# Fewer, larger loads for bias, output weights and keys; reordered last feed-forward column; PSUM-seeded tail and refactored final norm of the sample sequence

A Trainium2 kernel in Tile, reviewed for correctness before it was run.

## The reference

~~~python
import math
import jax, jax.numpy as jnp
from jax import lax
import numpy as np
D_MODEL = 1024
BATCH = 1
SEQ = 512
DEPTH = 1
DEC_BATCH = 1
DEC_SEQ = 1024
PAST_LEN = 128
MIX_WIDTH = D_MODEL
HEAD_DIM = 64
N_HEADS = 8
N_KV = 2
GROUP = N_HEADS // N_KV
ATTN_WIDTH = N_HEADS * HEAD_DIM
CONV_CH = MIX_WIDTH - ATTN_WIDTH
CONV_K = 31
WINDOW = 128
BLOCK = 128
N_BUCKETS = 32
MAX_DISTANCE = 128
D_FF = 2816
FFN_CONV_K = 3
PROJ_WIDTH = ATTN_WIDTH + 2 * N_KV * HEAD_DIM + 2 * CONV_CH
EPS = 1e-6
NEG = -1e30
kernel_name = "hybrid_bidir_window_gqa_conformer_convffn"
def _rmsnorm(x, g):
    x32 = x.astype(jnp.float32)
    y = x32 * lax.rsqrt(jnp.mean(x32 * x32, axis=-1, keepdims=True) + EPS)
    return (y * g.astype(jnp.float32)).astype(x.dtype)
def _layernorm(x, g, b):
    x32 = x.astype(jnp.float32)
    mu = jnp.mean(x32, axis=-1, keepdims=True)
    xc = x32 - mu
    y = xc * lax.rsqrt(jnp.mean(xc * xc, axis=-1, keepdims=True) + EPS)
    return (y * g.astype(jnp.float32) + b.astype(jnp.float32)).astype(x.dtype)
def _dwconv(x, w, b):
    k = w.shape[0]
    pad = (k - 1) // 2
    y = lax.conv_general_dilated(
        x, w[:, None, :].astype(x.dtype), window_strides=(1,), padding=[(pad, pad)],
        dimension_numbers=("NWC", "WIO", "NWC"), feature_group_count=x.shape[-1])
    return y + b.astype(x.dtype)
def _t5_buckets(rel):
    nb = N_BUCKETS // 2
    ret = (rel > 0).astype(jnp.int32) * nb
    n = jnp.abs(rel)
    max_exact = nb // 2
    nf = jnp.maximum(n, 1).astype(jnp.float32)
    large = max_exact + (jnp.log(nf / max_exact) / math.log(MAX_DISTANCE / max_exact)
                         * (nb - max_exact)).astype(jnp.int32)
    large = jnp.minimum(large, nb - 1)
    return ret + jnp.where(n < max_exact, n, large)
def _band_bias(rel_bias):
    qi = jnp.arange(BLOCK, dtype=jnp.int32)[:, None]
    kj = jnp.arange(3 * BLOCK, dtype=jnp.int32)[None, :] - BLOCK
    rel = kj - qi
    vals = rel_bias.astype(jnp.float32)[_t5_buckets(rel)]
    vals = jnp.transpose(vals, (2, 0, 1)).reshape(N_KV, GROUP, BLOCK, 3 * BLOCK)
    band = jnp.abs(rel) <= WINDOW
    return vals, band
def _band_blocks(t, nb):
    b = t.shape[0]
    tp = jnp.pad(t, ((0, 0), (BLOCK, BLOCK), (0, 0), (0, 0))).reshape(b, nb + 2, BLOCK, N_KV, HEAD_DIM)
    return jnp.concatenate([tp[:, :-2], tp[:, 1:-1], tp[:, 2:]], axis=2)
def _window_attn(q, k, v, bias, band, sink):
    b, s, _ = q.shape
    nb = s // BLOCK
    qb = q.reshape(b, nb, BLOCK, N_KV, GROUP, HEAD_DIM)
    kb = _band_blocks(k.reshape(b, s, N_KV, HEAD_DIM), nb)
    vb = _band_blocks(v.reshape(b, s, N_KV, HEAD_DIM), nb)
    kpos = jnp.arange(nb)[:, None] * BLOCK + jnp.arange(3 * BLOCK)[None, :] - BLOCK
    kvalid = (kpos >= 0) & (kpos < s)
    mask = band[None] & kvalid[:, None, :]
    sc = jnp.einsum("bnqhgd,bnkhd->bnhgqk", qb, kb,
                    preferred_element_type=jnp.float32) * (HEAD_DIM ** -0.5)
    sc = sc + bias[None, None]
    sc = jnp.where(mask[None, :, None, None], sc, NEG)
    sk = sink.astype(jnp.float32).reshape(N_KV, GROUP, 1, 1)
    m = jnp.maximum(jnp.max(sc, axis=-1, keepdims=True), sk)
    p = jnp.exp(sc - m)
    denom = jnp.sum(p, axis=-1, keepdims=True) + jnp.exp(sk - m)
    p = (p / denom).astype(v.dtype)
    o = jnp.einsum("bnhgqk,bnkhd->bnqhgd", p, vb)
    return o.reshape(b, s, ATTN_WIDTH)
def _trunk(x, bias, band, norm_attn_g, w_in, attn_sink, conv_dw_w, conv_dw_b, conv_ln_g,
           conv_ln_b, w_out, norm_ffn_g, w_up, ffn_dw_w, ffn_dw_b, w_down, norm_final_g):
    kv_w = N_KV * HEAD_DIM
    for l in range(DEPTH):
        h = _rmsnorm(x, norm_attn_g[l])
        z = h @ w_in[l]
        q = z[..., :ATTN_WIDTH]
        k = z[..., ATTN_WIDTH:ATTN_WIDTH + kv_w]
        v = z[..., ATTN_WIDTH + kv_w:ATTN_WIDTH + 2 * kv_w]
        c0 = ATTN_WIDTH + 2 * kv_w
        ca = z[..., c0:c0 + CONV_CH]
        cb = z[..., c0 + CONV_CH:]
        a_out = _window_attn(q, k, v, bias, band, attn_sink[l])
        c = ca * jax.nn.sigmoid(cb)
        c = _dwconv(c, conv_dw_w[l], conv_dw_b[l])
        c = jax.nn.silu(_layernorm(c, conv_ln_g[l], conv_ln_b[l]))
        x = x + jnp.concatenate([a_out, c], axis=-1) @ w_out[l]
        h = _rmsnorm(x, norm_ffn_g[l])
        u = _dwconv(h @ w_up[l], ffn_dw_w[l], ffn_dw_b[l])
        x = x + (jax.nn.silu(u[..., :D_FF]) * u[..., D_FF:]) @ w_down[l]
    return _rmsnorm(x, norm_final_g)
def setup_inputs(seed: int = 0) -> dict:
    key = jax.random.key(seed)
    ks = jax.random.split(key, 20)
    f32 = jnp.float32
    nrm = lambda k, shape, scale: jax.random.normal(k, shape, f32) * scale
    return {
        "x_prompt": nrm(ks[0], (BATCH, SEQ, D_MODEL), 1.0),
        "x_sample": nrm(ks[1], (DEC_BATCH, DEC_SEQ, D_MODEL), 1.0),
        "rel_bias": nrm(ks[2], (N_BUCKETS, N_HEADS), 0.5),
        "norm_attn_g": 1.0 + nrm(ks[3], (DEPTH, D_MODEL), 0.02),
        "w_in": nrm(ks[4], (DEPTH, D_MODEL, PROJ_WIDTH), D_MODEL ** -0.5),
        "attn_sink": nrm(ks[5], (DEPTH, N_HEADS), 0.5),
        "conv_dw_w": nrm(ks[6], (DEPTH, CONV_K, CONV_CH), CONV_K ** -0.5),
        "conv_dw_b": nrm(ks[7], (DEPTH, CONV_CH), 0.02),
        "conv_ln_g": 1.0 + nrm(ks[8], (DEPTH, CONV_CH), 0.02),
        "conv_ln_b": nrm(ks[9], (DEPTH, CONV_CH), 0.02),
        "w_out": nrm(ks[10], (DEPTH, MIX_WIDTH, D_MODEL), MIX_WIDTH ** -0.5),
        "norm_ffn_g": 1.0 + nrm(ks[11], (DEPTH, D_MODEL), 0.02),
        "w_up": nrm(ks[12], (DEPTH, D_MODEL, 2 * D_FF), D_MODEL ** -0.5),
        "ffn_dw_w": nrm(ks[13], (DEPTH, FFN_CONV_K, 2 * D_FF), FFN_CONV_K ** -0.5),
        "ffn_dw_b": nrm(ks[14], (DEPTH, 2 * D_FF), 0.02),
        "w_down": nrm(ks[15], (DEPTH, D_FF, D_MODEL), D_FF ** -0.5),
        "norm_final_g": 1.0 + nrm(ks[16], (D_MODEL,), 0.02),
    }
def reference(x_prompt, x_sample, rel_bias, norm_attn_g, w_in, attn_sink, conv_dw_w, conv_dw_b,
              conv_ln_g, conv_ln_b, w_out, norm_ffn_g, w_up, ffn_dw_w, ffn_dw_b, w_down,
              norm_final_g):
    bias, band = _band_bias(rel_bias)
    y_prompt = _trunk(x_prompt, bias, band, norm_attn_g, w_in, attn_sink, conv_dw_w, conv_dw_b,
                      conv_ln_g, conv_ln_b, w_out, norm_ffn_g, w_up, ffn_dw_w, ffn_dw_b, w_down,
                      norm_final_g)
    y_sample = _trunk(x_sample, bias, band, norm_attn_g, w_in, attn_sink, conv_dw_w, conv_dw_b,
                      conv_ln_g, conv_ln_b, w_out, norm_ffn_g, w_up, ffn_dw_w, ffn_dw_b, w_down,
                      norm_final_g)
    return (y_prompt, y_sample)
_drawn_inputs = setup_inputs
def setup_inputs(seed=0):
    import zlib
    import numpy as np
    out = dict(_drawn_inputs(seed))
    spreads = {}
    factors = {'norm_attn_g': 5.847,
     'attn_sink': 8.0,
     'conv_dw_b': 13.579,
     'conv_ln_g': 20.672,
     'conv_ln_b': 20.55,
     'norm_ffn_g': 10.892,
     'ffn_dw_b': 11.234,
     'norm_final_g': 23.557}
    for name, (base, spread) in spreads.items():
        noise = np.random.default_rng([zlib.crc32(name.encode()), seed]).standard_normal(out[name].shape)
        drawn = base * np.exp(spread * noise) if base else spread * noise
        out[name] = __import__('jax').numpy.asarray(drawn.astype(out[name].dtype))
    for name, factor in factors.items():
        out[name] = (out[name] * factor).astype(out[name].dtype)
    return out
~~~

## The kernel before

This version passed the check below.

Parts that the change does not touch are left out, as marked.

~~~python
from collections import deque
from contextlib import ExitStack
import concourse.bass as bass
import concourse.tile as tile
from concourse import mybir
from concourse._compat import with_exitstack
from concourse.masks import make_identity
F32 = mybir.dt.float32
F32R = mybir.dt.float32r
BF16 = mybir.dt.bfloat16
AF = mybir.ActivationFunctionType
ALU = mybir.AluOpType
P = 128
D = 1024
KC = D // P
NT = 512
HD = 64
NH = 8
NKV = 2
GRP = NH // NKV
ATT = NH * HD
CCH = 512
CK = 31
PAD = CK // 2
FF = 2816
NJ = FF // P
EPS = 1e-6
NEG = -1e30
QSCALE = HD ** -0.5
COL_K = ATT
COL_V = ATT + NKV * HD
COL_CA = ATT + 2 * NKV * HD
COL_CB = COL_CA + CCH
RA, RB, RBO, RD, RN, RE = 1.2, 0.8, 2.5, 0.44, 0.8, 0.9
CA, CB = 0.9, 0.4
CLO, CD = 0.6, 0.65
NOFF = (4, 7)
SCB, SCD = "aapa", "vaap"
WOP, WOA, DW, DW2 = 1, 5, 2, 2
NE = 2
YN = 2
OB = "uc"
FT, PT = 4, (1, 3, 5)
GP = 1
NW = 16
BL = 9
SA = 4
AP = 1
KW = 21
class Slots:
    def __init__(self, pool, classes):
        self.pool, self.free, self.n = pool, [], 0
        for kind, (count, size) in classes.items():
            for i in range(count):
                self.free.append((f"{kind}{i}", size))
    def tile(self, shape, dt=F32, nbytes=4, among=None):
# ... lines 57 to 66 left out
        return Held(self, slot, (self.pool(slot[0]) if callable(self.pool) else self.pool).tile([P] + list(shape), dt, tag=slot[0], name=f"{slot[0]}_{self.n}", bufs=1))
class Held:
    def __init__(self, slots, slot, t):
        self.slots, self.slot, self.t = slots, slot, t
    def __getitem__(self, i):
        return self.t[i]
    def __del__(self):
        self.slots.free.append(self.slot)
@with_exitstack
def tile_hybrid_encoder(ctx: ExitStack, tc: tile.TileContext, xs, rel_bias, norm_attn_g, w_in,
# ... lines 77 to 79 left out
    cst = ctx.enter_context(tc.tile_pool(name="cst", bufs=1))
    sml = ctx.enter_context(tc.tile_pool(name="sml", bufs=1))
    big = ctx.enter_context(tc.tile_pool(name="big", bufs=1))
    dr = ctx.enter_context(tc.tile_pool(name="dr", bufs=1, space=bass.MemoryType.DRAM))
    ps_guards = [tc.tile_pool(name=f"ps{i}", bufs=1, space=bass.MemoryType.PSUM) for i in range(4)]
# ... lines 85 to 90 left out
    def sm(n):
        return sb.tile([n])
    def bank(job):
        return banks.tile([NT], among=use[job])
    GR = [dict(g=0, nN=1, nb=4, x=xs[0], o=outs[0], T=512), dict(g=1, nN=2, nb=8, x=xs[1], o=outs[1], T=1024)]
    xT = [laid["xpT"], laid["xsT"][0], laid["xsT"][1]]
    nhalf = cst.tile([P, 4], F32, name="nhalf")
    warm = cst.tile([P, 4], F32, name="warm")
    sinkb = cst.tile([P, NH], F32, name="sinkb")
    nsink = cst.tile([P, NH], F32, name="nsink")
    ident = cst.tile([P, P], F32, name="ident")
    vecs = cst.tile([P, 96], F32, name="vecs")
    nc.scalar.dma_start(vecs[:, :72], laid["vecs"])
    nc.gpsimd.memset(nhalf[:], -0.5)
    make_identity(nc, ident)
    def rstd_of(ss, n, out):
        nc.gpsimd.tensor_scalar(out, ss, 1.0 / n, EPS, op0=ALU.mult, op1=ALU.add)
        nc.gpsimd.tensor_tensor(out, out, nhalf[:, :out.shape[1]], op=ALU.pow)
    def load_x(G, tt):
        x = sb.tile([D])
        nc.sync.dma_start(x[:], G["x"][tt * P:(tt + 1) * P, :])
        return x
    def chunk_raw(src, i):
        raw = sb.tile([KC, P])
        nc.sync.dma_start(raw[:].rearrange("p k c -> p (k c)"), src[i])
        return raw
    def split(raw, dve=False):
        shape = list(raw.t.shape[1:])
        hi, lo = sb.tile(shape, F32R), sb.tile(shape, F32R)
        nc.scalar.copy(hi[:], raw[:])
        (nc.vector if dve else nc.gpsimd).tensor_tensor(lo[:], raw[:], hi[:].bitcast(F32), op=ALU.subtract)
        return hi, lo
    cs = [[("cb", c, COL_CB + c * P), ("ca", c, COL_CA + c * P)] for c in range(4)]
# ... lines 124 to 130 left out
    def want_raw(i):
        if i < nch and i not in raws and i not in ws:
            raws[i] = chunk_raw(laid["w_in"], order[i][2] // P)
    def want_w(i):
        if i < nch and i not in ws:
            want_raw(i)
            ws[i] = split(raws.pop(i))
    class Halves:
        def __init__(self, parts):
            self.parts = parts
        def __getitem__(self, i):
            t, k = self.parts[i[1]]
            return t[:, k, :]
    def load_xT(nt):
        n = 1 if nt == 0 else 2
        for k in range(0, KC, n):
            x = sb.tile([n, NT])
# ... lines 148 to 151 left out
    def load_rows(nt):
        G, t0 = (GR[0], 0) if nt == 0 else (GR[1], 4 * (nt - 1))
        for tt in range(4):
            xq[nt, "row", tt] = load_x(G, t0 + tt)
    h1, xq, rbs, first_w = {}, {}, {}, []
    PIECES = ((0, 1), (1, 1), (2, 2), (4, 2), (6, 2))
    for k0, n in PIECES:
        w = sb.tile([n, 2 * P])
        nc.scalar.dma_start(w[:], laid["w_first"][k0:k0 + n].rearrange("k p c -> p k c"))
        first_w.append(w)
        w = None
    load_xT(0)
    load_rows(0)
    load_xT(1)
    nc.scalar.activation(warm[:], nhalf[:], AF.Exp)
    for _ in range(NW // 4):
        pt = bank("step")
        for i in range(4):
            nc.tensor.transpose(pt[:, i * P:(i + 1) * P], ident[:], ident[:])
        pt = None
    gA, gF, cvb = vecs[:, 0:8], vecs[:, 8:16], vecs[:, 16:20]
    lng, lnb, fb = vecs[:, 20:24], vecs[:, 24:28], vecs[:, 28:72]
    def square_sum(x, ss, k):
        junk = sb.tile([D], BF16, 2)
        if k % 2 == 0:
            nc.scalar.activation(junk[:], x[:], AF.Square, accum_out=ss)
        else:
            nc.vector.tensor_tensor_reduce(out=junk[:], in0=x[:], in1=x[:], scale=1.0, scalar=0.0,
                                           op0=ALU.mult, op1=ALU.add, accum_out=ss)
    def spread(rs, job):
        wide_rs = sb.tile([4, P])
# ... lines 183 to 189 left out
    def transposed(xn, g, h):
        for kc in range(KC):
# ... lines 192 to 194 left out
            hi, lo = sb.tile([NT], F32R), sb.tile([NT], F32R)
# ... lines 196 to 233 left out
    qsd = [dr.tile([4, P, NH, P], F32, name=f"qsd{i}") for i in range(3)]
    vsd = dr.tile([P, 2, NKV, 4, P], F32, name="vsd")
    ksd = dr.tile([HD, NKV, 2, 1024], F32, name="ksd")
    catd = dr.tile([8, P, 2, 4 * P], F32, name="catd")
    cvd = {1: dr.tile([P, 4, GR[1]["T"]], F32, name="cvd1")}
    rs2 = cst.tile([P, 12], F32, name="rs2")
    convs, late, kept = deque(), deque(), {}
    def conv_items(g, c, cp):
        T = GR[g]["T"]
# ... lines 243 to 246 left out
        for n in range(T // NT):
            src = lambda t: cp[:, t + n * NT:t + (n + 1) * NT]
            pacc = sb.tile([NT])
            def offload(k):
# ... lines 251 to 253 left out
                else:
                    pr = sb.tile([NT])
# ... lines 256 to 280 left out
    def evac(kind, c, nt, src):
        g, n = (0, 0) if nt == 0 else (1, nt - 1)
        rb = rbs[nt]
        T = GR[g]["T"]
        cols = slice(n * NT, (n + 1) * NT)
        if kind == "cb":
            t = sb.tile([NT])
# ... lines 288 to 290 left out
        elif kind == "ca":
            if n == 0:
                cp = sb.tile([T + 64])
# ... lines 294 to 300 left out
        elif kind == "q":
            hi, lo = sb.tile([NT], F32R), sb.tile([NT], F32R)
            f = sb.tile([NT])
# ... lines 304 to 311 left out
        elif kind == "k":
            hi, lo = sb.tile([NT], F32R), sb.tile([NT], F32R)
# ... lines 314 to 316 left out
            for kv in range(NKV):
                if g == 0:
                    kt[0, kv] = [sb.tile([T], F32R) for _ in range(2)]
# ... lines 320 to 326 left out
        else:
            vs = sb.tile([NT])
# ... lines 329 to 334 left out
            for kv in range(NKV):
                v = sb.tile([4, P], F32R)
# ... lines 337 to 345 left out
    class Cut:
        def __init__(self, held, c):
            self.held, self.c = held, c
        def __getitem__(self, i):
            return self.held[i[0], i[1], self.c * P:(self.c + 1) * P]
    def raw_h1(nt, kc):
        t, m = xq.pop((nt, kc))
        x, hi, lo = t[:, m, :], sb.tile([NT], F32R), sb.tile([NT], F32R)
# ... lines 354 to 356 left out
    def first_pieces():
        ws[0], ws[1] = [(Halves([]), Halves([])) for _ in range(2)]
        for (k0, n), w in zip(PIECES, first_w):
            hi, lo = sb.tile([n, 2 * P], F32R), sb.tile([n, 2 * P], F32R)
# ... lines 361 to 369 left out
    def row_scale(nt):
# ... lines 371 to 375 left out
        rbs[nt] = sb.tile([NT])
# ... lines 377 to 400 left out
    cvw = cst.tile([P, 128], F32, name="cvw")
    fw = cst.tile([P, 192], F32, name="fw")
    nc.sync.dma_start(cvw[:, :CK * 4], laid["cvw"])
    load_xT(2)
    want_raw(2)
    nc.sync.dma_start(fw[:, :132], laid["fw"])
    nc.sync.dma_start(sinkb[:], attn_sink[0].partition_broadcast(P))
    row_scale(0)
    nc.vector.tensor_scalar_mul(cvw[:, :CK * 4], cvw[:, :CK * 4], 0.5)
    load_rows(1)
    for kc in range(KC):
        raw_h1(1, kc)
    def constants():
# ... lines 414 to 418 left out
    def bias_to_dram():
        oh = sb.tile([NT])
        nc.sync.dma_start(oh[:33, :], onehot)
        rb = cst.tile([33, NH], F32, name="rb")
        nc.sync.dma_start(rb[:32, :], rel_bias)
        nc.vector.memset(rb[32:33, :], NEG)
        pbk = bank("step")
        nc.tensor.matmul(pbk[:NH, :], rb[:33, :], oh[:33, :], start=True, stop=True)
        bv = sb.tile([NT])
        nc.scalar.copy(bv[:NH, :], pbk[:NH, :])
        bvd = dr.tile([NH, NT], F32, name="bvd")
        nc.sync.dma_start(bvd[:], bv[:NH, :])
        d = dr.tile([P, NH, NT], F32, name="bbd")
        nc.sync.dma_start(d[:], bvd[:].partition_broadcast(P))
        return d
    bias = []
    def load_bias(n):
        b0 = bbd[:]
        for h in range(0, NH, n):
            bt = sb.tile([n, 3 * P])
            for e in range(n):
                nc.sync.dma_start(bt[:, e, :], bass.AP(b0.tensor, b0.offset + (h + e) * NT + P - 1, [[NH * NT - 1, P], [1, 3 * P]]))
                bias.append((bt, e))
    pace.update(rate=RA, conv=CA, late=0)
    NALL = 4
    for nt in range(3):
        if nt:
            pps.update({(nt, c): bank("step") for c in range(2)})
            for kc in range(KC):
                beside(nt, kc)
        if nt == 1:
            for kc in range(KC):
                raw_h1(2, kc)
            want_w(2)
# ... lines 453 to 475 left out
    rbs.pop(0)
    blocks = [(G, b) for G in GR for b in range(G["nb"])]
    NB = len(blocks)
    qt, cats, units = {}, {}, {}
    def load_q(u):
        if u < 2 * NB and u not in qt:
            q = sb.tile([GRP, P], F32R)
# ... lines 483 to 489 left out
    def scores(u):
# ... lines 491 to 501 left out
        for j in range(GRP):
# ... lines 503 to 507 left out
            p = sb.tile([3 * P + 1])
# ... lines 509 to 528 left out
    def cat_of(i, part):
        if (i, part) not in cats:
            cats[i, part] = (sb.tile([4, P], F32R), sb.tile([4, P], F32R))
        return cats[i, part]
    def values(u):
# ... lines 534 to 540 left out
        def turn(n):
# ... lines 542 to 544 left out
            hi, lo = sb.tile([NT], F32R), sb.tile([NT], F32R)
# ... lines 546 to 563 left out
        c, d = sb.tile([NT]), sb.tile([NT])
# ... lines 565 to 582 left out
    def load_cat(i):
        cats[i, 0] = (sb.tile([4, P], F32R), sb.tile([4, P], F32R))
        for L in range(2):
            nc.sync.dma_start(cats[i, 0][L][:].bitcast(F32), catd[blocks[i][1], :, L, :].rearrange("p (j t) -> p j t", t=P))
    def conv_norm(i):
# ... lines 588 to 593 left out
        else:
            held = sb.tile([4, P])
# ... lines 596 to 610 left out
        xh = sb.tile([CCH])
# ... lines 612 to 618 left out
        y, t = sb.tile([4, P]), sb.tile([4, P])
        for c in range(4):
            nc.scalar.activation(y[:, c, :], p2[:, c * P:(c + 1) * P], AF.Identity,
                                 scale=lng[:, c:c + 1], bias=lnb[:, c:c + 1])
        nc.scalar.activation(t[:], y[:], AF.Tanh)
        nc.vector.scalar_tensor_tensor(t[:], t[:], 1.0, y[:], op0=ALU.add, op1=ALU.mult)
        nc.scalar.copy(cat[0][:], t[:])
        nc.vector.tensor_tensor(cat[1][:], t[:], cat[0][:].bitcast(F32), op=ALU.subtract)
        yield 0.0
    xr, x1, wo = {}, {}, {}
    x1d = [dr.tile([P, D], F32, name=f"x1d{i}") for i in range(8)]
    def out_half(i, n):
        G, b = blocks[i]
        if i not in xr:
            xr[i] = load_x(G, b)
        x = xr[i]
        po = bank("out")
        s = slice(n * NT, (n + 1) * NT)
        for kc in range(KC):
            wh, wl = wo[kc, n]
            ch, cl = (t[:, kc % 4, :] for t in cats[i, kc // 4])
            nc.tensor.matmul(po[:], ch, wh[:], start=(kc == 0), stop=False)
            nc.tensor.matmul(po[:], ch, wl[:], start=False, stop=False)
            nc.tensor.matmul(po[:], cl, wh[:], start=False, stop=(kc == KC - 1))
            if kc % 2 == 1 and kc < KC - 1:
                yield 0.0
        nc.vector.tensor_tensor(x[:, s], po[:], x[:, s], op=ALU.add)
        if n == 1:
            x1[i] = x
            if G["g"] == 1:
                nc.sync.dma_start(x1d[i - 4][:], x[:])
            ss = sm(1)
            junk = sb.tile([D], BF16, 2)
            nc.scalar.activation(junk[:], x[:], AF.Square, accum_out=ss[:])
            rstd_of(ss[:], D, rs2[:, i:i + 1])
            cats.pop((i, 0)), cats.pop((i, 1))
            xr.pop(i)
        yield 0.0
    wor = {}
    def load_wo(kc, n):
        raw = wor[kc, n] = sb.tile([NT])
        s = slice(n * NT, (n + 1) * NT)
        if kc < 4:
            for kv in range(NKV):
                r0 = (kv * GRP + kc) * HD
                nc.sync.dma_start(raw[kv * HD:(kv + 1) * HD, :], w_out[0, r0:r0 + HD, s])
        else:
            nc.sync.dma_start(raw[:], w_out[0, kc * P:(kc + 1) * P, s])
    def split_wo(kc, n, dve=False):
        wo[kc, n] = split(wor.pop((kc, n)), dve)
    def load_kv():
        for kv in range(NKV):
            kt[1, kv] = [sb.tile([1024], F32R) for _ in range(2)]
            for L in range(2):
                for half in range(2):
                    nc.sync.dma_start(kt[1, kv][L][half * HD:(half + 1) * HD, :].bitcast(F32), ksd[:, kv, L, :])
        for n in range(2):
            vt[1 + n] = [sb.tile([4, P], F32R) for _ in range(NKV)]
            for kv in range(NKV):
                nc.sync.dma_start(vt[1 + n][kv][:].bitcast(F32), vsd[:, n, kv])
    h2 = {}
    def make_h2(g, n):
        ts = []
        for i in range(n * 4, n * 4 + 4):
            k = i if g == 0 else 4 + i
            a = sb.tile([D])
            nc.vector.tensor_scalar_mul(a[:], x1[k][:], rs2[:, k:k + 1])
            ts.append(a)
        h2[g, n] = []
        yield from transposed(ts, gF, h2[g, n])
# ... lines 689 to 693 left out
    def prompt_attention():
        yield from attention(0, 8, {u: normed(u - 4) for u in range(4, 8)})
        for kv in range(NKV):
            kt.pop((0, kv))
        vt.pop(0)
    def prompt_out():
        for n in range(2):
            for kc in range(KC):
                if (kc, n) not in wor:
                    load_wo(kc, n)
            yield 0.0
            for kc in range(KC):
                split_wo(kc, n, kc % 2 < DW)
                if kc % 2 == 1:
                    yield 0.0
            for i in range(4):
                if n == 0 and i == 3:
                    for kc in range(WOP):
                        load_wo(kc, 1)
                while i not in ready:
                    yield 0.0
                yield from out_half(i, n)
# ... lines 716 to 754 left out
    def want_dn_raw(k):
        j = seq[k][1]
        dnr[k] = []
        for n in range(2):
            raw = sb.tile([NT])
# ... lines 760 to 769 left out
    def up_half(k, half):
# ... lines 771 to 781 left out
        for n in range(nN):
            u = sb.tile([NT])
# ... lines 784 to 792 left out
    def gate(ug, uv, pool):
        gs = []
        for a, b in zip(ug, uv):
            t = sb.tile([NT])
# ... lines 797 to 799 left out
            hi, lo = sb.tile([NT], F32R), sb.tile([NT], F32R)
# ... lines 801 to 804 left out
    def down(G, parts, fin):
        base = 4 * G["g"]
        for tt in range(G["nb"]):
# ... lines 808 to 820 left out
            if fin is not None:
                ss, rs = sm(2), sm(2)
                o = sb.tile([D])
# ... lines 824 to 864 left out
    def ffn_end(G):
        for n in range(G["nN"]):
            h2.pop((G["g"], n))
        fin = sb.tile([D])
# ... lines 869 to 908 left out
    L, R = slice(0, NT), slice(NT, W2)
# ... lines 910 to 913 left out
    def split_of(src, dve=False):
        hi, lo = sb.tile([NT], F32R), sb.tile([NT], F32R)
# ... lines 916 to 918 left out
    gFb = sb.tile([D])
    nc.sync.dma_start(gFb[:], norm_ffn_g[0].partition_broadcast(P))
    A, rows = {}, {}
    def scaled(i):
        t, b = divmod(i - 4, 4)
        x = rows[t, b] = sb.tile([D])
# ... lines 925 to 932 left out
        s1 = rows["s1", b] = sb.tile([NT])
        s2 = rows["s2", b] = sb.tile([NT])
# ... lines 935 to 947 left out
    def turned(i, get):
        for c in range(4):
            held, ap = get()
            for b in range(4):
                nc.tensor.transpose(ap[:, b * P:(b + 1) * P], block_rows(i, b)[:, c * P:(c + 1) * P], ident[:])
            hi, lo = A[i, c] = (sb.tile([NT], F32R), sb.tile([NT], F32R))
            nc.scalar.copy(hi[:], ap)
            sub(lo[:], ap, hi[:].bitcast(F32))
            held = None
            yield 0.0
        key = {6: "s2", 5: "s1", 7: 1, 3: 0}.get(i)
# ... lines 959 to 965 left out
    def reserve(n):
        for slot in [s for s in sb.free if s[0][0] == "q"][:n]:
            sb.free.remove(slot)
            raws.free.append(slot)
    def load_up(j, half):
        if j < NJ:
            r = uraw[j, half] = raws.tile([KC, P])
            nc.sync.dma_start(r[:].rearrange("p k c -> p (k c)"), laid["w_up"][half * NJ + j])
    def block_up(j, half, k):
        return uraw[j, half][:, 4 * k:4 * k + 4, :].rearrange("p k c -> p (k c)")
    class Part:
        def __init__(self, held, n):
            self.held, self.n = held, n
        def __getitem__(self, i):
            return self.held[:, self.n, :][i]
    def sums_up(j):
        if j < NJ:
            g0, g1, v0, v1 = (block_up(j, half, k) for half in range(2) for k in range(2))
            t = third_sum[j] = sb.tile([NT])
            sub(t[:], v1, v0)
            sub(v0, v0, g0)
            sub(g0, v1, v0)
            sub(g1, g1, g0)
    def split_up(j, *which, apart=False):
        if j >= NJ:
            return
        for i in which:
            if i == 7:
                held = third_sum.pop(j)
                src = held[:]
            else:
                src = block_up(j, *{1: (0, 0), 2: (0, 1), 6: (0, 0), 4: (0, 1), 5: (1, 0), 3: (1, 1)}[i])
            if not apart and any(s[0][0] in "qc" for s in sb.free):
                t = sb.tile([2, NT], F32R)
                hi, lo = Part(t, 0), Part(t, 1)
            else:
                hi, lo = sb.tile([NT], F32R), sb.tile([NT], F32R)
            ops[j, i] = hi, lo
            nc.scalar.copy(hi[:], src)
            sub(lo[:], src, hi[:].bitcast(F32), nc.gpsimd)
            held = None
            done.add((j, i))
        for half, pair in ((0, (6, 4)), (1, (5, 3))):
            if (j, half) in uraw and all((j, i) in done for i in pair):
                uraw.pop((j, half))
    def prod(out, j, i, start, stop, between=None):
        whi, wlo = ops.pop((j, i))
        go = dict(skip_group_check=not start)
        for c in range(4):
            hi, lo = A[i, c]
            s = slice(c * P, (c + 1) * P)
            nc.tensor.matmul(out, whi[:, s], hi[:], start=(start and c == 0), stop=False, **go)
            nc.tensor.matmul(out, whi[:, s], lo[:], start=False, stop=False, **go)
            nc.tensor.matmul(out, wlo[:, s], hi[:], start=False, stop=(stop and c == 3), **go)
            if j == NJ - 1:
                A.pop((i, c))
            if between is not None:
# ... lines 1023 to 1028 left out
    for i in range(4, NB - 2):
        if i + NE < NB:
            side.appendleft(conv_norm(i + NE))
        if i == 8:
            side.append(turned(1, old_bank))
        for n in range(2):
            out_blocks(i, n)
# ... lines 1036 to 1045 left out
    out_blocks(NB - 1, 0)
    for kc in range(KC):
        wo.pop((kc, 0))
    side.append(turned(2, old_bank))
    sums_up(0)
    sums_up(1)
    out_blocks(NB - 2, 1)
    split_up(0, 4, 6, apart=True)
    split_up(1, 4, 6, apart=True)
    out_blocks(NB - 1, 1)
    drain(side)
    wo.clear()
    cats.clear()
    gFb = None
    for guard in reversed(ps_guards):
        guard.__exit__(None, None, None)
    ps2 = [ctx.enter_context(tc.tile_pool(name=f"pw{i}", bufs=1, space=bass.MemoryType.PSUM)) for i in range(2)]
    wide_banks = Slots(lambda tag: ps2[int(tag[1])], dict(w=(2, 4096)))
    pt_guard = tc.tile_pool(name="pt", bufs=1, space=bass.MemoryType.PSUM)
    turn_banks = Slots(pt_guard.__enter__(), dict(t=(4, 2048)))
    def wide():
        return wide_banks.tile([W2])
    NPAIR = NJ // 2
    ga = {(i, p): dr.tile([P, NT], F32, name=f"ga{i}_{p}") for i in range(1, 8) for p in range(NPAIR)}
    st = {}
    def pair_banks(j):
        st[j] = dict(x=wide(), wy=wide())
    def armed(out):
        hi, lo = A[1, 0]
        nc.tensor.matmul(out, hi[:, 0:P], hi[:], start=True, stop=True)
    def first(j):
        if j < NJ:
            pair_banks(j)
            s = st[j]
            prod(s["x"][:, L], j, 1, True, True)
            nc.scalar.copy(s["wy"][:, R], s["x"][:, L])
    def second(j, between=None):
        prod(st[j]["x"][:, L], j, 2, False, True, between)
    def sixth(j, between=None):
        s = st[j]
        s["u2"] = sb.tile([NT])
        prod(s["wy"][:, R], j, 6, False, True, between)
        nc.scalar.copy(s["u2"][:], s["wy"][:, R])
    def fourth(j, between=None, start=False):
        prod(st[j]["x"][:, R], j, 4, start, True, between)
    def seventh(j, between=None, seed=True):
        s = st[j]
        prod(s["wy"][:, R], j, 7, False, True, between)
        if seed:
            nc.scalar.copy(s["x"][:, R], s["wy"][:, R])
            y_sum(j)
        else:
            u3 = sb.tile([NT])
            nc.scalar.copy(u3[:], s["wy"][:, R])
            add(s["x"][:, R], s["x"][:, R], u3[:])
    def fifth(j):
        if j < NJ:
            s = st[j]
            prod(s["wy"][:, L], j, 5, True, True)
            s["p5"] = sb.tile([NT])
            nc.scalar.copy(s["p5"][:], s["wy"][:, L])
    def y_sum(j):
        Y = st[j]["wy"][:, R]
        add(Y, Y, st[j].pop("p5")[:])
    def third(j):
        s = st[j]
        W = s["wy"][:, L]
        prod(W, j, 3, False, True)
        add(W, W, s.pop("u2")[:])
    def dwconv(src, f):
        w = lambda t: fw[:, t * 44 + f:t * 44 + f + 1]
        u = sb.tile([W2])
# ... lines 1118 to 1121 left out
    def gate_part(j):
        s = st[j]
        ug = s["ug"] = dwconv(s.pop("x"), j)
        t = s["t"] = sb.tile([W2])
        nc.scalar.activation(t[:], ug[:], AF.Tanh, scale=0.5)
    even = {}
    def value_part(j):
# ... lines 1129 to 1142 left out
        e, x, y = even.pop(p), sb.tile([W2]), sb.tile([NT])
# ... lines 1144 to 1153 left out
    def turn_bank():
        b = turn_banks.tile([NT])
# ... lines 1156 to 1166 left out
    for j in range(2):
        st[j] = dict(x=wide())
        prod(st[j]["x"][:, L], j, 1, True, True)
        a = sb.tile([NT])
# ... lines 1171 to 1178 left out
    for i in range(2, 4):
        ps2.append(ctx.enter_context(tc.tile_pool(name=f"pw{i}", bufs=1, space=bass.MemoryType.PSUM)))
# ... lines 1181 to 1183 left out
    def arm():
        for j in range(2):
            Y = st[j]["wy"][:, R]
# ... lines 1187 to 1227 left out
    BRIEF = (("a", 1, 0), ("a", 2, 0), ("w", 1, 0))
    def load_next(n):
        for _ in range(n):
            if ahead:
# ... lines 1232 to 1235 left out
                elif key in BRIEF and p % 2 == 0 and p + 1 < NPAIR and roomy:
                    both = sb.tile([2, NT])
                    t, second_half[key, p + 1] = Part(both, 0), Part(both, 1)
                    both = None
                else:
                    t = sb.tile([NT])
# ... lines 1242 to 1249 left out
    ORDER = (1, 2, 5, 6, 7, 4, 3)
    need = {1: B11, 2: B21, 5: B12, 6: B22, 4: B21, 3: B22}
    for i in ORDER:
        for p in range(NPAIR):
            ahead.append((("a", i, 0), p))
            if i in need:
                ahead.append((need[i], p))
    hl = {}
    def operands(i, p):
        while ("a", i, 0) not in [k for k, q in pr if q == p] or (i in need and (need[i], p) not in pr):
            load_next(1)
        a = pr.pop((("a", i, 0), p))
        if i == 1:
            b = pr[B11, p]
        elif i == 2:
            b = pr.pop((B21, p))
        elif i == 5:
            b = pr[B12, p]
            sub(b[:], b[:], pr[B11, p][:])
        elif i == 6:
            b = pr[B12, p]
            sub(b[:], pr.pop((B22, p))[:], b[:])
        elif i == 7:
            b = pr.pop((B11, p))
            sub(b[:], pr[B12, p][:], b[:])
        elif i == 4:
            b = pr.pop((B21, p))
            sub(b[:], b[:], pr.pop((B12, p))[:])
        else:
            b = pr.pop((B22, p))
        hl[i, p] = (split_of(a[:], True), split_of(b[:], True))
    steps = [(i, p) for i in ORDER for p in range(NPAIR)]
    LEAD = 4
    CAP = 48
    def mm_down(out, i, p, tt):
        (sh, sl), (th, tl) = hl[i, p]
        c = slice(tt * P, (tt + 1) * P)
        nc.tensor.matmul(out, sh[:, c], th[:], start=(p == 0), stop=False)
        nc.tensor.matmul(out, sh[:, c], tl[:], start=False, stop=False)
        nc.tensor.matmul(out, sl[:, c], th[:], start=False, stop=(p == NPAIR - 1))
    pair2 = lambda: [sb.tile([W2]) for _ in range(2)]
    xd = {}
    def load_x1(t, n):
        xd[t, n] = pair2()
        for w in range(2):
            for q in range(2):
# ... lines 1296 to 1298 left out
    def evacuate(i, pd):
        for w in range(2):
            z = pd[w]
            if i == 1:
                acc.setdefault("u", pair2())
                nc.scalar.copy(acc["u"][w][:], z[:])
            elif i == 2:
                acc.setdefault("o11", pair2())
                add(acc["o11"][w][:], z[:], acc["u"][w][:])
            elif i == 5:
                acc.setdefault("e", pair2())
                nc.scalar.copy(acc["e"][w][:], z[:])
            elif i == 6:
                add(acc["u"][w][:], z[:], acc["u"][w][:])
                acc.setdefault("o12", pair2())
                add(acc["o12"][w][:], acc["u"][w][:], acc["e"][w][:], nc.gpsimd)
            elif i == 7:
                add(acc["u"][w][:], z[:], acc["u"][w][:])
                add(acc["e"][w][:], acc["u"][w][:], acc["e"][w][:], nc.gpsimd)
            elif i == 4:
                add(acc["u"][w][:], z[:], acc["u"][w][:])
    def with_x(name, t, n):
        x = xd.pop((t, n))
        for w in range(2):
            add(acc[name][w][:], acc[name][w][:], x[w][:], nc.gpsimd if w else None)
    fins = []
    early = {}
    def left_first(tt):
        ss, o = early[tt] = sm(2), sb.tile([D])
        part = cut(o11, tt)
        nc.scalar.activation(o[:, L], part, AF.Square, accum_out=ss[:, 0:1])
        nc.vector.tensor_tensor(part, part, fins[0][:, L], op=ALU.mult)
    def finish(blk, parts, tail):
        ss, o = early.pop(blk) if tail else (sm(2), sb.tile([D]))
        rs = sm(2)
        for n in range(1 if tail else 0, 2):
            s = slice(n * NT, (n + 1) * NT)
            nc.scalar.activation(o[:, s], parts[n], AF.Square, accum_out=ss[:, n:n + 1])
        nc.gpsimd.tensor_scalar(rs[:, 0:1], ss[:, 0:1], 1.0 / D, EPS, op0=ALU.mult, op1=ALU.add)
        nc.gpsimd.tensor_scalar(rs[:, 1:2], ss[:, 1:2], 1.0 / D, rs[:, 0:1], op0=ALU.mult, op1=ALU.add)
        nc.gpsimd.tensor_tensor(rs[:, 1:2], rs[:, 1:2], nhalf[:, 0:1], op=ALU.pow)
        for n in range(2):
            s = slice(n * NT, (n + 1) * NT)
            if n == 0 and not tail:
                nc.scalar.activation(o[:, s], parts[n], AF.Identity, scale=rs[:, 1:2])
                nc.gpsimd.tensor_tensor(o[:, s], o[:, s], fins[0][:, s], op=ALU.mult)
            elif n == 0:
                nc.scalar.activation(o[:, s], parts[n], AF.Identity, scale=rs[:, 1:2])
            else:
                nc.vector.scalar_tensor_tensor(o[:, s], parts[n], rs[:, 1:2], fins[0][:, s], op0=ALU.mult, op1=ALU.mult)
            nc.sync.dma_start(GR[1]["o"][blk * P:(blk + 1) * P, s], o[:, s])
    made = 0
    def make(k):
        nonlocal made
        while made <= min(k, len(steps) - 1):
            i, p = steps[made]
            operands(i, p)
            made += 1
    pd = []
    def down_step(k):
# ... lines 1359 to 1361 left out
        if p == 0:
            pd.extend(wide() for _ in range(2))
        for tt in range(4):
            mm_down(pd[tt // 2][:, (tt % 2) * NT:(tt % 2 + 1) * NT], i, p, tt)
        hl.pop((i, p))
        if p == NPAIR - 1:
            evacuate(i, pd)
            pd.clear()
        if i == 7 and p == 4:
            load_x1(0, 0)
        if i == 7 and p == 8:
            with_x("o11", 0, 0)
        if i == 4 and p == 2:
            load_x1(1, 1)
            fins.append(sb.tile([D]))
            nc.sync.dma_start(fins[0][:], norm_final_g.partition_broadcast(P))
        if i == 4 and p == 4:
            with_x("e", 1, 1)
        if i == 4 and p == 6:
            load_x1(0, 1)
        if i == 4 and p == 8:
            with_x("o12", 0, 1)
            load_x1(1, 0)
    for j in range(2, NJ):
        for half in range(2):
            load_up(j + 3, half)
        if j >= NJ - 3:
            sb.free.extend(raws.free)
            raws.free.clear()
        if j >= NJ - 2:
            load_next(4)
        split_up(j + 1, 1, 2)
        second(j)
        sums_up(j + 1)
        sixth(j)
        split_up(j + 1, 5)
        value_part(j - 1)
        first(j + 1)
        split_up(j + 1, 6)
        seventh(j)
        if j == NJ - 1:
            by_hand.__exit__(None, None, None)
            by_hand = tc.manual_schedule(engines={mybir.EngineType.SP, mybir.EngineType.PE})
            by_hand.__enter__()
            load_next(10)
            down_step(0)
        fifth(j + 1)
        split_up(j + 1, 7)
        fourth(j)
        gate_part(j)
        split_up(j + 1, 4)
        third(j)
        split_up(j + 1, 3)
    sb.free.extend(raws.free)
    value_part(NJ - 1)
    for k in range(1, len(steps) - NPAIR):
        down_step(k)
    with_x("u", 1, 0)
    u, e, o11, o12 = (acc.pop(n) for n in ("u", "e", "o11", "o12"))
    cut = lambda t, tt: t[tt // 2][:, (tt % 2) * NT:(tt % 2 + 1) * NT]
    base = len(steps) - NPAIR
    z = wide()
    for p in range(NPAIR):
        load_next(2)
        make(base + p + 4)
        for tt in range(2):
            mm_down(z[:, tt * NT:(tt + 1) * NT], 3, p, tt)
        if p % 3 == 1:
            tt = p // 3
            finish(4 + tt, (cut(u, tt), cut(e, tt)), False)
    for tt in range(2):
        add(cut(o12, tt), z[:, tt * NT:(tt + 1) * NT], cut(o12, tt))
        finish(tt, (cut(o11, tt), cut(o12, tt)), False)
    del z
    for tt in (2, 3):
        left_first(tt)
        z = wide()
        for p in range(NPAIR):
            mm_down(z[:, L], 3, p, tt)
        add(cut(o12, tt), z[:, L], cut(o12, tt))
        finish(tt, (cut(o11, tt), cut(o12, tt)), True)
        del z
    by_hand.__exit__(None, None, None)
_NAMES = ["x_prompt", "x_sample", "rel_bias", "norm_attn_g", "w_in", "attn_sink", "conv_dw_w",
          "conv_dw_b", "conv_ln_g", "conv_ln_b", "w_out", "norm_ffn_g", "w_up", "ffn_dw_w",
          "ffn_dw_b", "w_down", "norm_final_g"]
def _window_onehot(np):
    oh = np.zeros((33, 512), np.float32)
    edges = (8, 12, 16, 23, 32, 46, 64, 91)
    for i in range(511):
# ... lines 1452 to 1457 left out
        oh[b + (16 if rel > 0 else 0), i] = 1.0
    return oh
def _columns(a):
    return a.reshape(KC, P, -1, P).transpose(2, 1, 0, 3).reshape(-1, P, KC * P)
def _laid_out(np, v):
    cols = lambda a: a.reshape(-1, P).T
    w_in = v["w_in"][0]
    cb, ca = (w_in[:, c:c + P].reshape(KC, P, P) for c in (COL_CB, COL_CA))
    laid = dict(
        xpT=v["x_prompt"][0].T.reshape(KC, P, NT),
        xsT=v["x_sample"][0].reshape(2, NT, KC, P).transpose(0, 2, 3, 1),
        w_in=_columns(w_in),
        w_up=_columns(v["w_up"][0]),
        w_first=np.concatenate([cb, ca], axis=2),
        vecs=np.concatenate([cols(v[n]) for n in ("norm_attn_g", "norm_ffn_g", "conv_dw_b", "conv_ln_g", "conv_ln_b", "ffn_dw_b")], axis=1),
        cvw=cols(v["conv_dw_w"]),
        fw=cols(v["ffn_dw_w"]),
    )
    return {n: np.ascontiguousarray(a) for n, a in laid.items()}
def kernel(**inputs):
    import numpy as np
    import concourse.bacc as _bacc
    from concourse.bass_utils import run_bass_kernel_spmd as _run
    nc = _bacc.Bacc("TRN2", target_bir_lowering=False, num_devices=1)
    arrays, aps = {}, {}
    values = {name: np.ascontiguousarray(inputs[name]) for name in _NAMES}
    for name, a in values.items():
        arrays[f"in_{name}"] = a
        aps[name] = nc.dram_tensor(f"in_{name}", a.shape, F32, kind="ExternalInput").ap()
    oh = _window_onehot(np)
    arrays["in_window_onehot"] = oh
    onehot = nc.dram_tensor("in_window_onehot", oh.shape, F32, kind="ExternalInput").ap()
    laid = {}
    for name, a in _laid_out(np, values).items():
        arrays[f"in_laid_{name}"] = a
        laid[name] = nc.dram_tensor(f"in_laid_{name}", a.shape, F32, kind="ExternalInput").ap()
    yp = nc.dram_tensor("out_prompt", (1, 512, 1024), F32, kind="ExternalOutput").ap()
    ys = nc.dram_tensor("out_sample", (1, 1024, 1024), F32, kind="ExternalOutput").ap()
    with tile.TileContext(nc, schedule_with_timeline_sim=True) as tc:
        tile_hybrid_encoder(tc, [aps["x_prompt"][0], aps["x_sample"][0]],
                            *[aps[n] for n in _NAMES[2:]], onehot, laid, [yp[0], ys[0]])
    r = _run(nc, [arrays], core_ids=[0])
    return r.results[0]["out_prompt"], r.results[0]["out_sample"]
~~~

## The change

The change cuts DMA count and shortens the end of the kernel. Bias rows, `w_out` chunks (now pre-laid on the host) and the duplicated key rows each arrive in one transfer, and the last up-projection column runs products 4 and 3 before product 7. In the tail, the right half of blocks 2 and 3 is accumulated by the PE on top of `o12`, which is seeded into PSUM ahead of time. The final RMS norm folds `sqrt(D)` into the gain and carries the left half's sum of squares as one extra PSUM column, so that a single Square pass gives the whole sum.

~~~diff
--- before.py
+++ after.py
@@ -134,8 +134,13 @@
     def want_w(i):
         if i < nch and i not in ws:
             want_raw(i)
             ws[i] = split(raws.pop(i))
+    class Part:
+        def __init__(self, held, n):
+            self.held, self.n = held, n
+        def __getitem__(self, i):
+            return self.held[:, self.n, :][i]
     class Halves:
         def __init__(self, parts):
             self.parts = parts
         def __getitem__(self, i):
@@ -435,11 +440,10 @@
     def load_bias(n):
         b0 = bbd[:]
         for h in range(0, NH, n):
             bt = sb.tile([n, 3 * P])
-            for e in range(n):
-                nc.sync.dma_start(bt[:, e, :], bass.AP(b0.tensor, b0.offset + (h + e) * NT + P - 1, [[NH * NT - 1, P], [1, 3 * P]]))
-                bias.append((bt, e))
+            nc.sync.dma_start(bt[:], bass.AP(b0.tensor, b0.offset + h * NT + P - 1, [[NH * NT - 1, P], [NT, n], [1, 3 * P]]))
+            bias.extend((bt, e) for e in range(n))
     pace.update(rate=RA, conv=CA, late=0)
     NALL = 4
     for nt in range(3):
         if nt:
@@ -656,23 +660,25 @@
         yield 0.0
     wor = {}
     def load_wo(kc, n):
         raw = wor[kc, n] = sb.tile([NT])
-        s = slice(n * NT, (n + 1) * NT)
-        if kc < 4:
-            for kv in range(NKV):
-                r0 = (kv * GRP + kc) * HD
-                nc.sync.dma_start(raw[kv * HD:(kv + 1) * HD, :], w_out[0, r0:r0 + HD, s])
-        else:
-            nc.sync.dma_start(raw[:], w_out[0, kc * P:(kc + 1) * P, s])
+        nc.sync.dma_start(raw[:], laid["w_out"][n, :, kc, :])
+    def load_wo_pair(kc, n):
+        both = sb.tile([2, NT])
+        nc.sync.dma_start(both[:], laid["w_out"][n, :, kc:kc + 2, :])
+        for m in range(2):
+            wor[kc + m, n] = Part(both, m)
     def split_wo(kc, n, dve=False):
-        wo[kc, n] = split(wor.pop((kc, n)), dve)
+        raw = wor.pop((kc, n))
+        hi, lo = wo[kc, n] = sb.tile([NT], F32R), sb.tile([NT], F32R)
+        nc.scalar.copy(hi[:], raw[:])
+        (nc.vector if dve else nc.gpsimd).tensor_tensor(lo[:], raw[:], hi[:].bitcast(F32), op=ALU.subtract)
     def load_kv():
         for kv in range(NKV):
             kt[1, kv] = [sb.tile([1024], F32R) for _ in range(2)]
             for L in range(2):
-                for half in range(2):
-                    nc.sync.dma_start(kt[1, kv][L][half * HD:(half + 1) * HD, :].bitcast(F32), ksd[:, kv, L, :])
+                k = ksd[:, kv, L, :]
+                nc.sync.dma_start(kt[1, kv][L][:].bitcast(F32), bass.AP(k.tensor, k.offset, [[0, 2]] + list(k.ap)))
         for n in range(2):
             vt[1 + n] = [sb.tile([4, P], F32R) for _ in range(NKV)]
             for kv in range(NKV):
                 nc.sync.dma_start(vt[1 + n][kv][:].bitcast(F32), vsd[:, n, kv])
@@ -972,13 +978,8 @@
             r = uraw[j, half] = raws.tile([KC, P])
             nc.sync.dma_start(r[:].rearrange("p k c -> p (k c)"), laid["w_up"][half * NJ + j])
     def block_up(j, half, k):
         return uraw[j, half][:, 4 * k:4 * k + 4, :].rearrange("p k c -> p (k c)")
-    class Part:
-        def __init__(self, held, n):
-            self.held, self.n = held, n
-        def __getitem__(self, i):
-            return self.held[:, self.n, :][i]
     def sums_up(j):
         if j < NJ:
             g0, g1, v0, v1 = (block_up(j, half, k) for half in range(2) for k in range(2))
             t = third_sum[j] = sb.tile([NT])
@@ -1069,10 +1070,10 @@
     ga = {(i, p): dr.tile([P, NT], F32, name=f"ga{i}_{p}") for i in range(1, 8) for p in range(NPAIR)}
     st = {}
     def pair_banks(j):
         st[j] = dict(x=wide(), wy=wide())
-    def armed(out):
-        hi, lo = A[1, 0]
+    def armed(out, hi=None):
+        hi = hi or A[1, 0][0]
         nc.tensor.matmul(out, hi[:, 0:P], hi[:], start=True, stop=True)
     def first(j):
         if j < NJ:
             pair_banks(j)
@@ -1280,14 +1281,15 @@
         hl[i, p] = (split_of(a[:], True), split_of(b[:], True))
     steps = [(i, p) for i in ORDER for p in range(NPAIR)]
     LEAD = 4
     CAP = 48
-    def mm_down(out, i, p, tt):
+    def mm_down(out, i, p, tt, seeded=False):
         (sh, sl), (th, tl) = hl[i, p]
         c = slice(tt * P, (tt + 1) * P)
-        nc.tensor.matmul(out, sh[:, c], th[:], start=(p == 0), stop=False)
-        nc.tensor.matmul(out, sh[:, c], tl[:], start=False, stop=False)
-        nc.tensor.matmul(out, sl[:, c], th[:], start=False, stop=(p == NPAIR - 1))
+        go = dict(skip_group_check=seeded)
+        nc.tensor.matmul(out, sh[:, c], th[:], start=(p == 0 and not seeded), stop=False, **go)
+        nc.tensor.matmul(out, sh[:, c], tl[:], start=False, stop=False, **go)
+        nc.tensor.matmul(out, sl[:, c], th[:], start=False, stop=(p == NPAIR - 1), **go)
     pair2 = lambda: [sb.tile([W2]) for _ in range(2)]
     xd = {}
     def load_x1(t, n):
         xd[t, n] = pair2()
@@ -1322,32 +1324,38 @@
         for w in range(2):
             add(acc[name][w][:], acc[name][w][:], x[w][:], nc.gpsimd if w else None)
     fins = []
     early = {}
-    def left_first(tt):
-        ss, o = early[tt] = sm(2), sb.tile([D])
+    def squares(ss, n, part, o):
+        nc.scalar.activation(o, part, AF.Square, accum_out=ss[:, n:n + 1])
+        if n == 0:
+            nc.gpsimd.tensor_scalar(ss[:, 0:1], ss[:, 0:1], 1.0, D * EPS, op0=ALU.mult, op1=ALU.add)
+    def left_first(tt, z):
+        ss, o = early[tt] = sm(2), sb.tile([D + 4])
         part = cut(o11, tt)
-        nc.scalar.activation(o[:, L], part, AF.Square, accum_out=ss[:, 0:1])
+        squares(ss, 0, part, o[:, L])
+        nc.gpsimd.tensor_tensor(ss[:, 0:1], ss[:, 0:1], half[:], op=ALU.pow)
+        nc.scalar.copy(z[:, NT:NT + 1], ss[:, 0:1])
         nc.vector.tensor_tensor(part, part, fins[0][:, L], op=ALU.mult)
     def finish(blk, parts, tail):
         ss, o = early.pop(blk) if tail else (sm(2), sb.tile([D]))
-        rs = sm(2)
-        for n in range(1 if tail else 0, 2):
+        rs = sm(1)
+        if tail:
+            nc.scalar.activation(o[:, NT:D + 1], parts[2], AF.Square, accum_out=ss[:, 1:2])
+        else:
+            for n in range(2):
+                squares(ss, n, parts[n], o[:, n * NT:(n + 1) * NT])
+            nc.gpsimd.tensor_tensor(ss[:, 1:2], ss[:, 1:2], ss[:, 0:1], op=ALU.add)
+        nc.gpsimd.tensor_tensor(rs[:], ss[:, 1:2], nhalf[:, 0:1], op=ALU.pow)
+        for n in (1, 0):
             s = slice(n * NT, (n + 1) * NT)
-            nc.scalar.activation(o[:, s], parts[n], AF.Square, accum_out=ss[:, n:n + 1])
-        nc.gpsimd.tensor_scalar(rs[:, 0:1], ss[:, 0:1], 1.0 / D, EPS, op0=ALU.mult, op1=ALU.add)
-        nc.gpsimd.tensor_scalar(rs[:, 1:2], ss[:, 1:2], 1.0 / D, rs[:, 0:1], op0=ALU.mult, op1=ALU.add)
-        nc.gpsimd.tensor_tensor(rs[:, 1:2], rs[:, 1:2], nhalf[:, 0:1], op=ALU.pow)
-        for n in range(2):
-            s = slice(n * NT, (n + 1) * NT)
-            if n == 0 and not tail:
-                nc.scalar.activation(o[:, s], parts[n], AF.Identity, scale=rs[:, 1:2])
-                nc.gpsimd.tensor_tensor(o[:, s], o[:, s], fins[0][:, s], op=ALU.mult)
-            elif n == 0:
-                nc.scalar.activation(o[:, s], parts[n], AF.Identity, scale=rs[:, 1:2])
+            if n == 0:
+                nc.scalar.activation(o[:, s], parts[n], AF.Identity, scale=rs[:])
+                if not tail:
+                    nc.gpsimd.tensor_tensor(o[:, s], o[:, s], fins[0][:, s], op=ALU.mult)
             else:
-                nc.vector.scalar_tensor_tensor(o[:, s], parts[n], rs[:, 1:2], fins[0][:, s], op0=ALU.mult, op1=ALU.mult)
-            nc.sync.dma_start(GR[1]["o"][blk * P:(blk + 1) * P, s], o[:, s])
+                nc.vector.scalar_tensor_tensor(o[:, s], parts[n], rs[:], fins[0][:, s], op0=ALU.mult, op1=ALU.mult)
+            (nc.scalar if n == 0 and tail else nc.sync).dma_start(GR[1]["o"][blk * P:(blk + 1) * P, s], o[:, s])
     made = 0
     def make(k):
         nonlocal made
         while made <= min(k, len(steps) - 1):
@@ -1374,8 +1382,9 @@
         if i == 4 and p == 2:
             load_x1(1, 1)
             fins.append(sb.tile([D]))
             nc.sync.dma_start(fins[0][:], norm_final_g.partition_broadcast(P))
+            nc.scalar.activation(fins[0][:], fins[0][:], AF.Identity, scale=D ** 0.5)
         if i == 4 and p == 4:
             with_x("e", 1, 1)
         if i == 4 and p == 6:
             load_x1(0, 1)
@@ -1394,24 +1403,32 @@
         second(j)
         sums_up(j + 1)
         sixth(j)
         split_up(j + 1, 5)
+        last = j == NJ - 1
         value_part(j - 1)
+        if last:
+            fourth(j, None, True)
+            third(j)
         first(j + 1)
         split_up(j + 1, 6)
-        seventh(j)
-        if j == NJ - 1:
+        seventh(j, None, not last)
+        if last:
             by_hand.__exit__(None, None, None)
             by_hand = tc.manual_schedule(engines={mybir.EngineType.SP, mybir.EngineType.PE})
             by_hand.__enter__()
             load_next(10)
             down_step(0)
         fifth(j + 1)
         split_up(j + 1, 7)
-        fourth(j)
+        if last:
+            y_sum(j)
+        else:
+            fourth(j)
         gate_part(j)
         split_up(j + 1, 4)
-        third(j)
+        if not last:
+            third(j)
         split_up(j + 1, 3)
     sb.free.extend(raws.free)
     value_part(NJ - 1)
     for k in range(1, len(steps) - NPAIR):
@@ -1419,28 +1436,34 @@
     with_x("u", 1, 0)
     u, e, o11, o12 = (acc.pop(n) for n in ("u", "e", "o11", "o12"))
     cut = lambda t, tt: t[tt // 2][:, (tt % 2) * NT:(tt % 2 + 1) * NT]
     base = len(steps) - NPAIR
+    zs, half = [], sm(1)
+    nc.gpsimd.memset(half[:], 0.5)
     z = wide()
     for p in range(NPAIR):
         load_next(2)
         make(base + p + 4)
         for tt in range(2):
             mm_down(z[:, tt * NT:(tt + 1) * NT], 3, p, tt)
+        if p == 4:
+            for tt in (2, 3):
+                zs.append(wide())
+                armed(zs[-1][:, L], hl[3, p][0][0])
+                nc.scalar.copy(zs[-1][:, L], cut(o12, tt))
         if p % 3 == 1:
             tt = p // 3
             finish(4 + tt, (cut(u, tt), cut(e, tt)), False)
     for tt in range(2):
         add(cut(o12, tt), z[:, tt * NT:(tt + 1) * NT], cut(o12, tt))
         finish(tt, (cut(o11, tt), cut(o12, tt)), False)
     del z
     for tt in (2, 3):
-        left_first(tt)
-        z = wide()
+        z = zs.pop(0)
+        left_first(tt, z)
         for p in range(NPAIR):
-            mm_down(z[:, L], 3, p, tt)
-        add(cut(o12, tt), z[:, L], cut(o12, tt))
-        finish(tt, (cut(o11, tt), cut(o12, tt)), True)
+            mm_down(z[:, L], 3, p, tt, True)
+        finish(tt, (cut(o11, tt), z[:, L], z[:, 0:NT + 1]), True)
         del z
     by_hand.__exit__(None, None, None)
 _NAMES = ["x_prompt", "x_sample", "rel_bias", "norm_attn_g", "w_in", "attn_sink", "conv_dw_w",
           "conv_dw_b", "conv_ln_g", "conv_ln_b", "w_out", "norm_ffn_g", "w_up", "ffn_dw_w",
@@ -1460,16 +1483,18 @@
 def _columns(a):
     return a.reshape(KC, P, -1, P).transpose(2, 1, 0, 3).reshape(-1, P, KC * P)
 def _laid_out(np, v):
     cols = lambda a: a.reshape(-1, P).T
-    w_in = v["w_in"][0]
+    w_in, w_out = v["w_in"][0], v["w_out"][0]
     cb, ca = (w_in[:, c:c + P].reshape(KC, P, P) for c in (COL_CB, COL_CA))
     laid = dict(
         xpT=v["x_prompt"][0].T.reshape(KC, P, NT),
         xsT=v["x_sample"][0].reshape(2, NT, KC, P).transpose(0, 2, 3, 1),
         w_in=_columns(w_in),
         w_up=_columns(v["w_up"][0]),
         w_first=np.concatenate([cb, ca], axis=2),
+        w_out=np.concatenate([w_out[:ATT].reshape(NKV, GRP, HD, D).swapaxes(0, 1).reshape(GRP, P, D),
+                              w_out[ATT:].reshape(-1, P, D)]).reshape(KC, P, 2, NT).transpose(2, 1, 0, 3),
         vecs=np.concatenate([cols(v[n]) for n in ("norm_attn_g", "norm_ffn_g", "conv_dw_b", "conv_ln_g", "conv_ln_b", "ffn_dw_b")], axis=1),
         cvw=cols(v["conv_dw_w"]),
         fw=cols(v["ffn_dw_w"]),
     )
~~~

## The check

The check is the build for the chip, then a run in the instruction-level simulator with its race detector on. The run must end, and the outputs must be finite and agree with the reference within bounds. The ways it can end:

A. it passes
B. a data race: two accesses to the same memory (SBUF, PSUM or DRAM) that nothing orders, a PSUM bank conflict among them
C. a semaphore race: a wait that different increments can meet, or an increment or clear that is not ordered with a wait and can change what the wait sees
D. deadlock or hang: instructions wait on each other for ever, whether the build finds the cycle, the simulator stops, or the run times out
E. NaN or inf turns up in an output or on the way
F. wrong values: finite, but they differ from the reference by more than the check allows
G. a read of memory that was never written or still holds another tile's data, or an access out of bounds
H. the build refuses the kernel: no space, an operand or instruction that the hardware rules do not allow, or a check of the builder such as low-precision accumulation
I. the chip stops the program with an error

## The review, before the run

**Seeded tail (PSUM).**
- `armed(zs[-1][:, L], hl[3, p][0][0])` is a full-width matmul with `start=True, stop=True`, so every column of that bank has its written-bit set.
- `nc.scalar.copy(zs[-1][:, L], cut(o12, tt))` then replaces the data and leaves the bits alone. `mm_down(..., True)` never sets start, so it adds. This agrees with the Trainium skill's page "PSUM — Partial Sum Buffer", and the kernel already seeds `wy` in this way.
- `o12` is complete by then except for product 3: `with_x("o12", 0, 1)` ran at `i == 4 and p == 8`. Blocks 2 and 3 are in `o12[1]`, while the later `add` for blocks 0 and 1 touches `o12[0]`.
- `hl[3, 4]` exists, because `mm_down` has just used it. `Held` defines neither `__len__` nor `__bool__`, so `hi or A[1, 0][0]` keeps the argument and never looks up the popped `A[1, 0]`.

**Wide banks.** Two wide slots plus two added later make four. The peak is now `z` plus two `zs`, which is three. The two `pd` banks were released at `pd.clear()`. Their old readers precede the new writes in program order, so the manual PE order makes no cycle.

**Extra column.** `left_first` writes `z[:, NT:NT+1]` in the second bank while the PE accumulates in the first, so there is no bank conflict. The Square reads `z[:, 0:NT + 1]`, 513 columns, all written. Its output `o[:, NT:D + 1]` is also 513 wide and fits in `D + 4`.

**Norm arithmetic.** `ss0 = sum + D*EPS`; its root is squared again in the tail and added directly elsewhere. `rs = (sum + D*EPS)^-0.5` equals rstd/32, and `fins[0]` is scaled by `D ** 0.5 = 32`. In the tail the left half is multiplied by the gain in `left_first` after its Square, and by `rs` in `finish`. The prompt has its own `fin`.

**Last column.**
- `fourth(j, None, True)` opens a fresh group in `x[:, R]`; `seventh(..., seed=False)` adds `u3` there. This is the same sum as before.
- `third` needs M5 in `wy[:, L]` (from `fifth` one trip earlier) and `u2` (from `sixth`, just before). Both are present, and operands 3 and 4 were split one trip earlier.
- `y_sum` runs after `u3` is read and before `value_part(NJ - 1)`.

**Names.** The main scope's `half` was a loop integer. It becomes the 0.5 tile before `left_first` is first called, and its memset precedes use. `load_wo_pair` is never called.

**Layouts.**
- `w_out`: the first 512 rows go `(kv, g, hd)` → `(g, kv*64 + hd)`, matching the old `r0 = (kv * GRP + kc) * HD`. The final transpose gives `[n, p, kc, c]`.
- Bias: partition p, head h+e, column c reads element `P-1-p+c` of its row, at most 510 of 512.

**Doubtful places.**
- `load_kv` pairs a `[128, 1024]` destination with a `[2, 64, 1024]` source. Element order is right (copy, then row) and the destination keeps partitions in dim 0. Every other DMA shown has matching shapes, so a strict shape check would refuse this one. With an outer dimension of 2 it runs on few engines, per the Trainium skill's "DMA: Bandwidth & Descriptors"; that affects speed only.
- `sb.tile([D + 4])` needs 4112 bytes, more than a 4096-byte slot. The slots that held `cp` (`T + 64`, 4352 bytes for the sample) are large enough, but one must be free while eight accumulator tiles, `fins[0]` and 44 operand tiles are held. The slot table is not shown. **This line deserves the least trust.**

**Ordering.** Tile tracks the DRAM reads through hand-built patterns. `load_bias` already did this, and `partition_broadcast` already used a zero step. The tail's output on the ACT queue depends only on its own `o`.

Chances: A 74%, B 3%, C 1%, D 3%, E 2%, F 4%, G 2%, H 10%, I 1%.

Forecast: A

## The result

The version passed the check. It also gave the right result on a Trainium2 chip.

## Which parts matter

Each of these was run through the same check:

- the change without its part at lines 660 to 980 (from `s = slice(n * NT, (n + 1) * NT)`) of the kernel before: passed the check

## Why

The version passed the check and gave the right result on a Trainium2 chip. One ablation is shown: without the part at lines 660 to 980 (output-weight loads, key reload, the moved `Part` class), the change passed too. The norm, seeding, last-column and bias edits therefore stand without that part. Each slip named below is reasoning from the code; not run.

**Seeded accumulation.** `armed(zs[-1][:, L], hl[3, p][0][0])` is a full-width matmul with `start=True`, so all 512 columns of the bank carry a set written-bit. `nc.scalar.copy(zs[-1][:, L], cut(o12, tt))` then replaces the data. By the Trainium skill's page "PSUM — Partial Sum Buffer", a ScalarE write leaves the bits alone, so matmuls without start add to the seed. `start=(p == 0 and not seeded)` keeps start off. Keeping the old `start=(p == 0)` would have overwritten the seed and lost `o12` from the right half of blocks 2 and 3. The seed is complete at that point, because `with_x("o12", 0, 1)` ran at `i == 4 and p == 8`. Only product 3 is missing.

**The operand of `armed`.** `A[1, 0]` was popped in the last column, by `if j == NJ - 1: A.pop((i, c))`. `hi = hi or A[1, 0][0]` does not reach it, since `Held` has neither `__len__` nor `__bool__` and is always true. Without the new argument the lookup would have raised a KeyError while the kernel was traced.

**The extra column.** `nc.scalar.copy(z[:, NT:NT + 1], ss[:, 0:1])` lands in the second bank of `z`, while `mm_down(z[:, L], ...)` writes only the first. The Square then reads `z[:, 0:NT + 1]`: 513 columns, all written. A read one column wider would have met a column that this tile never wrote.

**Norm arithmetic.** `squares` adds `D * EPS` only for `n == 0`, so the total is D·(mean + EPS). Its power -0.5 is rstd/32, and `fins[0]` is scaled once by `D ** 0.5`, which is 32. In the tail the left sum enters as a root and is squared again by the Square pass. `left_first` squares `part` before it multiplies it by the gain; the opposite order would have put the gain into the statistic.

**Last column.** `fourth(j, None, True)` opens its own group in `x[:, R]`, and `seventh(j, None, not last)` adds `u3` there instead of seeding. `third(j)` finds `u2` from `sixth(j)` and product 5 from the previous trip's `fifth`. Calling `fourth` early but without start would have added to the old contents of a bank that nothing had seeded yet.

**Loads.** The bias pattern reads column `P - 1 - p + c` of each row, at most 510 of 512. Host-side `w_out` puts source row `(kv*GRP + kc)*HD + hd` at partition `kv*HD + hd`, as the replaced loads did. The key reload walks the same 64 rows twice, by `[[0, 2]] + list(k.ap)`, into 128 partitions. The full version passed, so the builder accepts that pairing of shapes here.

**What stays open.** `sb.tile([D + 4])` needs 4112 bytes. A slot was evidently found, but the slot table and the search are not printed, so its margin is unknown. `load_wo_pair` has no caller, so nothing was learned about it.

## On a chip

A simulator pass alone leaves open whether the real written-bits and bank timing behave as assumed for the seeded tail. The reported chip result closes that for the run made. The rule that ScalarE writes leave the bits alone rests on the Trainium skill's page "PSUM — Partial Sum Buffer"; nothing shown covers other inputs or repeated runs.

## The review in hindsight

The forecast was right. The deciding step was the seeded tail: "every column of that bank has its written-bit set", followed by the check that `o12` lacked only product 3 and that `hl[3, 4]` existed. The norm was also worked through to "rstd/32", which closed one risk of wrong values.

The weight on H came from two places. The key reload's unequal shapes were left as a worry, and the passing build answers it. The 4112-byte tile could not be settled from the lines printed, and the review said so.

One real gap is small. The review checked that the 513-column Square reads only written data, but not whether one instruction may cross from one PSUM bank into the next. The Trainium skill's "Advanced Engine Details and Errata" says trn2 allows reading several PSUM banks with one instruction.

## What to carry to other kernels

When a kernel seeds PSUM from ScalarE and then accumulates, with `skip_group_check` set on the accumulating matmuls as here, check at least three things in order: a matmul has set the bits on every column and partition quadrant in use, the seed is written after it, and in that bank and those quadrants no matmul carries start, and no PE transpose of 1- or 2-byte elements writes, between the bit-setting matmul and the last read of the sum. When a norm's scale and epsilon are folded into other factors, write the formula out for each path and count that each factor enters once. When an operand is popped near the end of a kernel, check every later user for its own source.
